# A change to a kernel

A Trainium2 kernel in raw Bass. Each change is traced through the code before it is run; then its result is given, and at the end why.

## The inputs

From the reference program:

~~~python
D_MODEL = 1024
BATCH = 1
SEQ = 512
DEPTH = 2
DEC_BATCH = 8
DEC_SEQ = 8
PAST_LEN = 1024
PAGE_SIZE = 128
N_META = 16
N_BRANCH = 4
BRANCH_W = 256
D_FF = 2816
CONV_C = 256
CONV_K = 31
RET_HEADS = 4
RET_DK = 64
RET_DV = 64
GLA_HEADS = 4
GLA_DK = 32
GLA_DV = 64
GLA_RANK = 16
GLA_TAU = 16.0
DIFF_HEADS = 4
DIFF_HD = 32
DIFF_VD = 2 * DIFF_HD
REL_BUCKETS = 32
REL_MAX_DIST = 128
CHUNK = 128
Q_BLOCK = 128
ROPE_BASE = 10000.0
EPS = 1e-6
IN_SIZES = (CONV_C, CONV_C,
            RET_HEADS * RET_DK, RET_HEADS * RET_DK, RET_HEADS * RET_DV, RET_HEADS * RET_DV,
            GLA_HEADS * GLA_DK, GLA_HEADS * GLA_DK, GLA_HEADS * GLA_DV, GLA_HEADS * GLA_DV, GLA_RANK,
            DIFF_HEADS * 2 * DIFF_HD, DIFF_HEADS * 2 * DIFF_HD, DIFF_HEADS * DIFF_VD,
            N_BRANCH * D_MODEL)
N_IN = sum(IN_SIZES)
kernel_name = "hybrid_gated_branch_decoder_step"
~~~

The reference program's inputs, by name, type and shape:

~~~text
x_prompt: float32 [1, 512, 1024]
x_sample: float32 [8, 8, 1024]
cache_k: float32 [2, 80, 128, 4, 64]
cache_v: float32 [2, 80, 128, 4, 64]
page_table: int32 [8, 8]
state_ret: float32 [2, 8, 4, 64, 64]
state_gla: float32 [2, 8, 4, 32, 64]
state_conv: float32 [2, 8, 30, 256]
meta_tokens: float32 [16, 1024]
rel_bias: float32 [32, 4]
norm_ffn1: float32 [2, 1024]
ffn1_gate: float32 [2, 1024, 2816]
ffn1_up: float32 [2, 1024, 2816]
ffn1_down: float32 [2, 2816, 1024]
norm_mix: float32 [2, 1024]
w_in: float32 [2, 1024, 7184]
b_in: float32 [2, 7184]
conv_w: float32 [2, 31, 256]
conv_b: float32 [2, 256]
conv_ln_g: float32 [2, 256]
conv_ln_b: float32 [2, 256]
ret_gn: float32 [2, 4, 64]
gla_alpha_w: float32 [2, 16, 128]
gla_alpha_b: float32 [2, 128]
gla_gn: float32 [2, 4, 64]
q_norm: float32 [2, 32]
k_norm: float32 [2, 32]
lam_q1: float32 [2, 32]
lam_k1: float32 [2, 32]
lam_q2: float32 [2, 32]
lam_k2: float32 [2, 32]
diff_subln: float32 [2, 64]
w_branch: float32 [2, 4, 256, 1024]
w_out: float32 [2, 1024, 1024]
norm_ffn2: float32 [2, 1024]
ffn2_gate: float32 [2, 1024, 2816]
ffn2_up: float32 [2, 1024, 2816]
ffn2_down: float32 [2, 2816, 1024]
~~~

## The kernel

This version passes the check below. Parts that the changes do not touch are left out, as marked.

~~~python
from contextlib import ExitStack
import math
import numpy as np
import concourse.bass as bass
from concourse import mybir
F32 = mybir.dt.float32
F32R = mybir.dt.float32r
U32 = mybir.dt.uint32
I32 = mybir.dt.int32
ALU = mybir.AluOpType
ACT = mybir.ActivationFunctionType
AX_X = mybir.AxisListType.X
ds = bass.ds
P = 128
D, FF, DEPTH = 1024, 2816, 2
KD, KF = D // P, FF // P
NB, NT = 8, 8
META, SEQ = 16, 512
TS = NB * NT
T = TS + META + SEQ
HALF = T // 2
LP = META + SEQ
PAST, PAGE = 1024, 128
PAGES = PAST // PAGE
POOL = NB * PAGES * 5 // 4
H = 4
CK = 31
EPS = 1e-6
ATT_SCALE = 32 ** -0.5
NEG = -1e30
RING = 4
WINDOWS = 5
# ... lines 33 to 44 left out
DQ, DK, RQ, RK, GQ, GK, RG, GR, CG, CA = 0, 2, 4, 6, 8, 9, 10, 12, 14, 16
NZ = len(Z_COLS)
# ... lines 47 to 49 left out
P_GB = P_ZB + NZ + 1
P_CW = P_GB + 32
P_CB, P_LG, P_LB = P_CW + 2 * CK, P_CW + 2 * CK + 2, P_CW + 2 * CK + 4
P_RGN, P_GGN = P_LB + 2, P_LB + 4
P_AB, P_SUB, P_QN, P_KN = P_GGN + 2, P_GGN + 3, P_GGN + 4, P_GGN + 5
P_LI, P_LI1 = P_KN + 1, P_KN + 2
P_LAM = P_KN + 3
P_AW = P_LAM + 4
NP_ = P_AW + P
CONSTS = 6
REL = PAST + NT
RL = REL + 127
SKEW = P - 1 + LP
GAMMA = [1.0 - 2.0 ** (-5 - h) for h in range(H)]
# ... lines 64 to 71 stand in the diff
    return sum(m <= n for m, _ in level_items)
def level_start(b):
    return 0 if b <= NT else TS if b <= META else TS + META
def split_cols(ap):
    return ap.rearrange("p (h t) -> p h t", h=2)
def build(nc, h_in, wstream, wlow, params, vbias, cache_k, cache_v, page_table, st_ret, st_gla,
# ... lines 78 to 80 left out
    scratch = nc.dram_tensor("bias_rows", (16, RL), F32).ap()
    skewed = nc.dram_tensor("bias_skewed", (P * (H * SKEW + 1),), F32).ap()
    with ExitStack() as ctx:
        def sem(name):
            return ctx.enter_context(nc.semaphore(name))
        at = -(-nc.sbuf_base // 32) * 32
        def place(name, shape, dt, offset):
            return nc.alloc_sbuf_tensor_at(name, shape, dt, offset=offset)
        def keep(name, shape, dt=F32):
            nonlocal at
            t = place(name, shape, dt, at)
            at += -(-4 * int(np.prod(shape[1:])) // 32) * 32
            return t
# ... lines 94 to 97 left out
        w_hi = keep("w_hi", [P, RING, 8, P], F32R)
        w_lo = keep("w_lo", [P, RING, 8, P], F32R)
        arena = at
        hid_hi = keep("hid_hi", [P, KF, T], F32R)
        hid_lo = keep("hid_lo", [P, KF, T], F32R)
        tmp = keep("tmp", [P, 2, T])
# ... lines 104 to 110 stand in the diff
        coef = keep("coef", [P, 8])
        hb = keep("hb", [P, 32])
        small = keep("small", [P, 2, 6])
        pages = keep("pages", [1, NB * PAGES], I32)
        assert at <= nc.sbuf_usable_end, at
        TB = 4 * T
        Z = place("Z", [P, NZ, T], F32, arena)
        V = place("V", [P, WINDOWS, 768], F32, arena + NZ * TB)
        od = place("od", [P, 2, T], F32, arena + NZ * TB + 15360)
        work = arena + NZ * TB + 15360 + 2 * TB
        GL = V[96:112, 0, 0:T]
        def area(name, shape, offset, dt=F32):
# ... lines 123 to 129 stand in the diff
        low_lo = area("low_lo", [P, 8, P], 40960, F32R)
        vb = area("vb", [P, 768], 45056)
        s_bias = area("s_bias", [P, PAST + NT], 32768)
        new_bias = area("new_bias", [P, 4, TS], 36896)
        new_mask = area("new_mask", [P, 4, TS], 37920)
        qbd = area("qbd", [P, 2, NB, 32], 38944)
# ... lines 136 to 169 left out
        g_ss = area("g_ss", [P, NB, 256], 39552)
        aw = area("aw", [P, P], 47744)
        g_seqs = area("g_seqs", [P, NB], 48256)
        g_ql = Z[:, 0:2, :]
# ... lines 174 to 191 stand in the diff
        d_acc = place("d_acc", [P, 2, T], F32, arena + (2 * KD + 4) * TB)
        assert (2 * KD + 6) * TB <= NZ * TB + 15360
        ps = ctx.enter_context(nc.psum_tensor("ps", [P, 8, 512], F32))
        def pair(p):
            return ps[:, 2 * p:2 * p + 2, 0:HALF]
# ... lines 197 to 210 left out
        normed = sem("normed")
# ... lines 212 to 219 left out
        phases_entered = sem("phases_entered")
# ... lines 221 to 224 left out
        def msem(name):
            cleared.append(sem(name))
            return cleared[-1]
        v_products, v_ready, z_ready = msem("v_products"), msem("v_ready"), msem("z_ready")
        low_loaded, low_high, low_split, low_product = (msem(n) for n in ("low_loaded", "low_high", "low_split", "low_product"))
        vector_chain, scalar_chain = msem("vector_chain"), msem("scalar_chain")
        vb_loaded, attn_tables_loaded, lam_ready = msem("vb_loaded"), msem("attn_tables_loaded"), msem("lam_ready")
        lam_products, lam_sums, lam_exps = msem("lam_products"), msem("lam_sums"), msem("lam_exps")
        keys_loaded = [msem(f"keys_loaded_{i}") for i in range(2)]
        values_loaded = [msem(f"values_loaded_{i}") for i in range(2)]
        qk_squared, qk_summed, qk_root, qk_normed = (msem(n) for n in ("qk_squared", "qk_summed", "qk_root", "qk_normed"))
        queries_placed = msem("queries_placed")
        sample_scores, sample_max, sample_exp, sample_scaled, sample_turned, sample_pt, sample_pv, sample_copied, sample_placed = (
            msem("sample_" + n) for n in ("scores", "max", "exp", "scaled", "turned", "pt", "pv", "copied", "placed"))
        prompt_bias_loaded = msem("prompt_bias_loaded")
        prompt_scores, prompt_max, prompt_exp, prompt_attn, prompt_turned, prompt_pt, prompt_pv, prompt_evac = (
# ... lines 241 to 247 left out
        alpha_product, alpha_log, gla_summed, gla_exp_b, gla_diff, gla_exp_last, gla_scaled, gla_blocks, gla_keys = (
            msem(n) for n in ("alpha_product", "alpha_log", "gla_summed", "gla_exp_b", "gla_diff", "gla_exp_last",
                              "gla_scaled", "gla_blocks", "gla_keys"))
        lvl_diff, lvl_exp, lvl_ready, lvl_scores, lvl_taken = (msem("level_" + n) for n in ("diff", "exp", "ready", "scores", "taken"))
        gla_mixed, gla_evac, gla_update, gla_state, gla_spread, gla_s_update, gla_s_state = (
            msem("gla_" + n) for n in ("mixed", "evac", "update", "state", "spread", "s_update", "s_state"))
# ... lines 254 to 271 stand in the diff
        block = ctx.enter_context(nc.Block())
        @block.sync
        def _(sp):
            def load_unit(quad, slot):
                sp.wait_ge(weights_low, 4 * quad + slot + 1)
                sp.dma_start(w_raw[:, slot, :, :], wstream[ds(4 * quad + slot, 1)].rearrange("a p (k m) -> (a p) k m", k=8)
                             ).then_inc(weights_loaded[slot], 16)
            def load_quads(l, first, count):
# ... lines 280 to 292 stand in the diff
            sp.wait_ge(consts_loaded, 16 * CONSTS)
            with sp.Fori(0, DEPTH) as l:
                load_quads(l, 1, U_MIX // RING)
                sp.wait_ge(mixers_open, l + 1)
                sp.sem_inc(phases_entered, 1)
# ... lines 298 to 308 stand in the diff
            sp.wait_ge(residual_added, 4 + 24 * DEPTH)
            sp.dma_start(y_out, hT[:, :, :]).then_inc(y_stored, 16)
            sp.wait_ge(y_stored, 16)
            for s in range(RING):
                sp.wait_ge(weights_loaded[s], 16 * (DEPTH * QUADS + 1))
        @block.gpsimd
        def _(pl):
# ... lines 316 to 329 left out
            pl.sem_inc(mixers_open, 1)
            with pl.Fori(0, DEPTH) as l:
                pl.wait_ge(mixers_open, l + 1)
                pl.sem_inc(phases_entered, 1)
                pl.wait_ge(x_ready, l * 24 + 16)
# ... lines 335 to 340 stand in the diff
                    src = bass.AP(tensor=scratch.tensor, offset=scratch.offset + NT - 1 - t,
                                  ap=[[RL, 16], [1, PAST + NT]])
                    pl.dma_start(s_bias[t:P - NT + t + 1:NT, :], src).then_inc(attn_tables_loaded, 16)
                pl.dma_start(new_mask[:, :, :], c_newmask).then_inc(attn_tables_loaded, 16)
                pl.wait_ge(qk_normed, 4)
# ... lines 346 to 351 stand in the diff
                pl.wait_ge(sample_placed, 4)
# ... lines 353 to 359 left out
                pl.dma_start(ss[:, :, :, :], st_ret[ds(l, 1)].rearrange("a p j b n -> (a p) j b n")).then_inc(ret_tables_loaded, 16)
                pl.wait_ge(ret_state, WINDOWS)
# ... lines 362 to 368 stand in the diff
                pl.dma_start(g_ss[:, :, :], st_gla[ds(l, 1)].rearrange("a p b n -> (a p) b n")).then_inc(gla_tables_loaded, 16)
                pl.dma_start(g_seqs[0:TS, :], c_seq).then_inc(gla_tables_loaded, 16)
                pl.dma_start(aw[96:112, :], params[ds(l, 1), 0:16, P_AW:P_AW + P].rearrange("a p n -> (a p) n")).then_inc(gla_tables_loaded, 16)
                pl.wait_ge(gla_state, WINDOWS)
# ... lines 373 to 387 stand in the diff
                pl.wait_ge(mixers_left, 4 * (l + 1))
                pl.sem_inc(phases_entered, 1)
                pl.dma_reset(range(nums[0], nums[-1] + 1))
                pl.sem_clear(range(nums[0], nums[-1] + 1))
                pl.sem_inc(mixers_open, 1)
# ... lines 393 to 397 left out
        def _(act):
# ... lines 399 to 436 left out
            def link(ins):
                chain[0] += 1
                ins.then_inc(scalar_chain, 1)
                act.wait_ge(scalar_chain, chain[0])
# ... lines 441 to 454 left out
            def attention_sample():
                for t in range(4 + 1):
                    if t < 4:
# ... lines 458 to 460 left out
                        act.activation(n_sq[:, t % 2, :], Z[:, t, :], ACT.Square).then_inc(qk_squared, 1)
                    if t >= 1:
                        act.wait_ge(qk_summed, t)
                        if t >= 3:
                            act.wait_ge(qk_normed, t - 2)
# ... lines 466 to 471 stand in the diff
                    act.wait_ge(sample_turned, p + 1)
                    act.activation(s_turn[:, 0:8, :], ps[:, 3:5, :].rearrange("p b (s r) -> p (b s) r", s=4), ACT.Copy).then_inc(sample_pt, 1)
                    act.activation(s_turn[0:TS, 8, :], ps[0:TS, 5, 0:P], ACT.Copy).then_inc(sample_pt, 1)
                    act.wait_ge(sample_pv, p + 1)
                    act.activation(s_out[:, :], ps[:, 6, 0:P], ACT.Copy).then_inc(sample_copied, 1)
            def prompt_steps():
                return [(j, h) for j in range(WINDOWS) for h in range(H)]
            def attention_prompt():
                def exps(x):
# ... lines 481 to 483 left out
                    for i in range(2):
                        act.activation(p_prob[0:n, x % 2, i, 0:ns], p_prob[0:n, x % 2, i, 0:ns], ACT.Exp,
                                       bias=small[0:n, x % 2, i:i + 1], accum_out=small[0:n, x % 2, 2 + i:3 + i]).then_inc(prompt_exp, 1)
# ... lines 487 to 512 left out
            def gla():
# ... lines 514 to 526 left out
                for n, b in enumerate(LEVELS):
# ... lines 528 to 530 left out
                    act.activation(view[:, :, 0:b // 2], view[:, :, 0:b // 2], ACT.Exp, scale=-1.0).then_inc(lvl_exp, 1)
                    act.activation(view[:, :, b // 2:b], view[:, :, b // 2:b], ACT.Exp).then_inc(lvl_exp, 1)
                for w in range(WINDOWS):
                    c0, n = window(w)
# ... lines 535 to 574 stand in the diff
                        for n in range(5):
# ... lines 576 to 596 left out
            with act.Fori(0, DEPTH) as l:
# ... lines 598 to 602 left out
                attention_sample()
# ... lines 604 to 610 stand in the diff
                residual(l, 8, U_OUT, 1)
# ... lines 612 to 615 left out
        def _(pe):
# ... lines 617 to 629 left out
            def sum_tile(p, mat, tile, start=True, stop=True):
                for half in range(2):
                    mm = pe.matmul(ps[:, 2 * p + half, 0:HALF], mat, tile[:, half * HALF:(half + 1) * HALF], start=start, stop=stop)
                return mm
# ... lines 634 to 685 left out
            def attention_sample():
# ... lines 687 to 695 left out
                for p in range(4):
                    if p:
                        pe.wait_ge(sample_max, p)
                    for b2 in range(2):
                        pe.wait_ge(keys_loaded[b2], 16 * PAGES * (p + 1))
                        for j in range(2):
# ... lines 702 to 708 stand in the diff
                    for s in range(8):
# ... lines 710 to 712 left out
                    for b2 in range(2):
                        pe.wait_ge(values_loaded[b2], 16 * PAGES * (p + 1))
                        for j in range(2):
                            r0 = 64 * b2 + 32 * j
# ... lines 717 to 818 left out
            def gla():
# ... lines 820 to 847 left out
                for w in range(WINDOWS):
# ... lines 849 to 866 left out
                    r0, rows = (64, META) if w == 0 else (0, P)
                    pe.matmul(ps[:, 4 + w % 2, 0:256], g_kt[r0:r0 + rows, w, :], V[r0:r0 + rows, w, 256:512], start=True, stop=True).then_inc(gla_update, 1)
                pe.wait_ge(gla_spread, 1)
                for q in range(4):
                    mm = pe.matmul(ps[:, q, :], g_kt[0:TS, 0, :], g_vm[0:TS, 2 * q:2 * q + 2, :], start=True, stop=True)
# ... lines 872 to 895 stand in the diff
                        for n in range(5):
# ... lines 897 to 899 left out
                            if n < 4:
# ... lines 901 to 906 stand in the diff
                                    last.then_inc(*((branch_products, 1) if b < 3 else (units_multiplied, 1)))
                pe.wait_ge(merged_ready, KD)
                pe.drain().then_inc(mixers_left, 1)
            pe.sem_inc(units_multiplied, RING)
# ... lines 911 to 936 left out
        def _(v):
            def split_low(quad, slot):
                v.wait_ge(weights_high, 4 * quad + slot + 1)
                v.tensor_tensor(w_lo[:, slot, :, :], w_raw[:, slot, :, :], w_hi[:, slot, :, :].bitcast(F32), ALU.subtract).then_inc(weights_low, 1)
            def unit_done(quad, slot):
                v.wait_ge(units_multiplied, 4 * quad + slot + 1 + RING)
            def norm(l, i):
                w = l * 3 + i
# ... lines 945 to 951 stand in the diff
                    v.wait_ge(x_high, 8 * w + k + 1)
                    v.wait_ge(normed, 8 * w + k + 1)
                    v.tensor_tensor(x_lo[:, k, :], fresh[k % 3], x_hi[:, k, :].bitcast(F32), ALU.subtract).then_inc(x_ready, 1)
# ... lines 955 to 993 left out
            def link(ins):
                chain[0] += 1
                ins.then_inc(vector_chain, 1)
                v.wait_ge(vector_chain, chain[0])
# ... lines 998 to 1018 left out
            def attention_sample():
# ... lines 1020 to 1028 left out
                link(v.tensor_tensor(coef[:, 4:5], coef[:, 4:5], prm[:, P_LI:P_LI + 1], ALU.subtract))
                v.scalar_tensor_tensor(coef[:, 5:6], coef[:, 1:2], coef[:, 4:5], coef[:, 0:1], ALU.mult, ALU.add)
                link(v.memset(qbd[:, :, :, :], 0.0))
                v.wait_ge(qk_normed, 4)
                for j in range(2):
                    for g in range(4):
# ... lines 1035 to 1044 stand in the diff
                        v.wait_ge(sample_turned, p)
                    link(v.tensor_tensor_reduce(out=s_prob[:, 0:PAST], in0=ps[:, 0:2, :].rearrange("p b c -> p (b c)"), in1=s_bias[:, 0:PAST],
                                                scale=ATT_SCALE, scalar=-3e38, op0=ALU.add, op1=ALU.max, accum_out=coef[:, 7:8]))
                    link(v.tensor_tensor_reduce(out=s_prob[:, PAST:PAST + TS], in0=ps[:, 2, 0:TS], in1=new_bias[:, p, :],
                                                scale=ATT_SCALE, scalar=coef[:, 7:8], op0=ALU.add, op1=ALU.max, accum_out=coef[:, 6:7]))
                    v.tensor_scalar(coef[:, 6:7], coef[:, 6:7], -1.0, None, ALU.mult).then_inc(sample_max, 1)
                    v.wait_ge(sample_exp, p + 1)
# ... lines 1052 to 1057 stand in the diff
                        for j in range(2):
# ... lines 1059 to 1064 stand in the diff
                    j, h = steps[x]
# ... lines 1066 to 1071 left out
                    for i in range(2):
                        src = ps[0:n, 2 * i:2 * i + 2, :].rearrange("p b c -> p (b c)")[:, 0:ns]
                        ins = v.tensor_tensor_reduce(out=p_prob[0:n, x % 2, i, 0:ns], in0=src, in1=p_bias[0:n, h, LP - P - t0:LP - P - t0 + ns],
                                                     scale=ATT_SCALE, scalar=-3e38, op0=ALU.add, op1=ALU.max, accum_out=small[0:n, x % 2, 4 + i:5 + i])
# ... lines 1076 to 1146 left out
            def gla():
# ... lines 1148 to 1208 left out
                for w in range(WINDOWS):
# ... lines 1210 to 1214 left out
                    for h in range(H):
                        block_ = g_st[32 * h:32 * h + 32, 64 * h:64 * h + 64]
                        ins = v.scalar_tensor_tensor(block_, block_, g_eb[32 * h:32 * h + 32, last:last + 1],
# ... lines 1218 to 1221 left out
                for h in range(H):
                    block_ = g_ss[32 * h:32 * h + 32, :, 64 * h:64 * h + 64]
                    decay = g_eb[32 * h:32 * h + 32, 0:TS].rearrange("p (b t) -> p b t", b=NB)[:, :, NT - 1:NT].to_broadcast([32, NB, 64])
                    ins = v.tensor_tensor(block_, block_, decay, ALU.mult)
                link(ins)
                v.wait_ge(gla_s_update, 1)
                for h in range(H):
                    block_ = g_ss[32 * h:32 * h + 32, :, 64 * h:64 * h + 64]
# ... lines 1230 to 1302 stand in the diff
                        for n in range(4):
# ... lines 1304 to 1341 left out
            with v.Fori(0, DEPTH) as l:
# ... lines 1343 to 1347 left out
                attention_sample()
# ... lines 1349 to 1355 stand in the diff
                residual(l, 8, U_OUT, 1, 1.0)
# ... lines 1357 to 1406 left out
    ones = np.stack([(b[:, None] == b[None, :]) for b in block_of], axis=1).astype(f)
# ... lines 1408 to 1410 left out
    part = row // 8 % 2
    coef = np.stack([part == 0, part == 1], axis=1).astype(f)
# ... lines 1413 to 1433 left out
    low = np.zeros((DEPTH, P, 8, P), f)
    prm = np.zeros((DEPTH + 1, P, NP_), f)
# ... lines 1436 to 1525 left out
~~~

## The check

Each version is built for the chip and then run in the instruction-level simulator with its race detector on. The run must end, and the outputs must be finite and agree with the reference within bounds. A version can fail by a data race, a semaphore race, a deadlock, NaN or inf, wrong values, a read of memory that it has not written, or a refusal by the build. The simulator fills memory that was never written with NaN and refuses most reads of bytes that still belong to an earlier tile. The race detector takes semaphore waits and drains, with what follows from them, as order. Queue order serves between TensorE's matmuls and transposes, except in the row-tile case below; on another engine it does not order a compute instruction's write after an earlier compute instruction's read, whatever the distance. It also counts as data races, when nothing orders them, two engines on one PSUM bank and 32-partition quadrant, reads included; two matmuls from different row tiles of one tiling mode into one bank and quadrant; and two Pool instructions in which different Q7 cores both read or both write the same 16 partitions, the cores being counted from each operand's start partition. A wait on an engine's compute instruction covers its earlier compute instructions. Most reads of SBUF or PSUM bytes last written under another tensor's name are refused, padding included.

## Change 1, to the kernel above

~~~diff
--- before.py
+++ after.py
@@ -64,8 +64,6 @@
 LEVELS = (128, 64, 32, 16, 8, 4, 2)
 def window(w):
     return (0, TS + META) if w == 0 else (TS + META + P * (w - 1), P)
-def centered_before(i):
-    return i // 2
 level_items = [(n, w) for n in range(len(LEVELS) + 1) for w in range(WINDOWS)
                if w or n == 0 or LEVELS[n - 1] <= META]
 def items_through(n):
@@ -104,7 +102,8 @@
         gu = keep("gu", [P, 2, T])
         arena_end = at
         fresh = (gu[:, 0, :], gu[:, 1, :], tmp[:, 1, :])
-        ssum = keep("ssum", [P, T])
+        sum_room = at
+        ssum = keep("ssum", [P, 2 * NB * (CK - 1 + NT)])[:, 0:T]
         prm = keep("prm", [P, NP_ - P])
         ones = keep("ones", [P, 3, P])
         ident = keep("ident", [P, P])
@@ -123,7 +122,7 @@
             size = 4 * int(np.prod(shape[1:]))
             assert offset % 32 == 0 and work + offset + size <= arena_end, (name, offset, size)
             return place(name, shape, dt, work + offset)
-        kpage = area("kpage", [P, 2, PAGES, 2, P], 0)
+        kpage = area("kpage", [P, 2, PAGES, 2 * P], 0)
         vpage = area("vpage", [P, 2, PAGES, 256], 16384)
         low_raw = area("low_raw", [P, 8, P], 32768)
         low_hi = area("low_hi", [P, 8, P], 36864, F32R)
@@ -174,18 +173,19 @@
         g_kl = Z[:, 2:4, :]
         g_b = Z[:, RK, :]
         g_eb = Z[:, RK + 1, :]
-        UE_S = NB * 38
-        ue = area("ue", [P, 2, UE_S + 30 + LP], 0)
-        hn_sq = area("hn_sq", [P, 2, T], 40992)
-        hn_root = area("hn_root", [P, 2, T], 36256)
+        ue_s = place("ue_s", [P, 2, NB, CK - 1 + NT], F32, sum_room)
+        ue_p = Z[:, CA:CA + 2, 0:CK - 1 + LP]
+        glu = area("glu", [P, 2, T], 40992)
+        hn_root = area("hn_root", [P, 4, T], 0)
+        hn_sq = area("hn_sq", [P, 4, T], 12032)
         TG = 0
         branch_tiles = [Z[:, CG, :], Z[:, CG + 1, :], Z[:, RQ, :], Z[:, RQ + 1, :],
                         Z[:, GQ, :], Z[:, GQ + 1, :], od[:, 0, :], od[:, 1, :]]
         rb = place("rb", [33, 16], F32, arena)
         bucket = place("bucket", [33, RL], F32, arena + 64)
         brow = place("brow", [16, RL], F32, arena + 4736)
-        br_hi = area("br_hi", [P, 8, T], 0, F32R)
-        br_lo = area("br_lo", [P, 8, T], 18944, F32R)
+        br_hi = area("br_hi", [P, 8, T], 12032, F32R)
+        br_lo = area("br_lo", [P, 8, T], 30976, F32R)
         m_hi = place("m_hi", [P, KD, T], F32R, arena)
         m_lo = place("m_lo", [P, KD, T], F32R, arena + KD * TB)
         d_sg = place("d_sg", [P, 4, T], F32, arena + 2 * KD * TB)
@@ -254,18 +254,18 @@
         conv_loaded, conv_tanh, conv_gated, conv_rows, conv_done = (msem("conv_" + n) for n in ("loaded", "tanh", "gated", "rows", "done"))
         hn_summed, hn_centered, hn_squared, hn_totalled, hn_root_ready, hn_normed = (
             msem("head_norm_" + n) for n in ("mean", "centered", "squared", "totalled", "root", "normed"))
+        conv_steps, silu_ready = msem("conv_steps"), msem("silu_ready")
         act_tanh, br_ready, br_high, br_split = msem("branch_tanh"), msem("branch_ready"), msem("branch_high"), msem("branch_split")
         mixers_stored = msem("mixers_stored")
         gate_tanh, branch_products, branch_taken, merged_steps, merged_high, merged_ready = (
             msem(n) for n in ("gate_tanh", "branch_products", "branch_taken", "merged_steps", "merged_high", "merged_ready"))
         nums = [s.num for s in cleared]
         assert nums == list(range(nums[0], nums[0] + len(nums)))
-        HEAD_NORMS = (
-            (od, 0, None, 1, 64, False, False),
-            (Z, RQ, P_RGN, 1, 64, True, False),
-            (Z, GQ, P_GGN, 1, 64, False, False),
-            (Z, CG, P_LG, 0, 256, True, True),
-        )
+        od_tiles, gla_tiles, ret_tiles, conv_tiles = ([(branch_tiles[n + i], c + i) for i in range(2)]
+                                                      for n, c in ((6, 0), (4, P_GGN), (2, P_RGN), (0, P_LG)))
+        HEAD_NORMS = ((3, 64, od_tiles[0:1]), (0, 64, od_tiles[1:2]), (1, 64, gla_tiles[0:1]), (2, 64, gla_tiles[1:2]),
+                      (3, 64, ret_tiles[0:1]), (0, 64, ret_tiles[1:2]), (1, 256, conv_tiles))
+        FINISHED = (6, 7, 4, 5, 2, 3, 0, 1)
         MIXER_STORES = 10
         POOL_LOADS = ((vb_loaded, 1), (low_loaded, 1), (attn_tables_loaded, 9), (prompt_bias_loaded, 1),
                       (ret_tables_loaded, 8), (gla_tables_loaded, 6), (conv_loaded, 2))
@@ -280,13 +280,10 @@
                 with sp.Fori(0, count) as i:
                     for s in range(RING):
                         load_unit(l * QUADS + first + i, s)
-            def load_pages(l, b):
+            def load_pages(l, b, cache, room, loaded):
                 for pg in range(PAGES):
                     page = sp.value_load(pages[0:1, b * PAGES + pg:b * PAGES + pg + 1], min_val=0, max_val=POOL - 1)
-                    sp.dma_start(kpage[:, b % 2, pg, :, :], cache_k[ds(l * POOL + page, 1)].rearrange("a p (j s) -> (a p) j s", j=2)
-                                 ).then_inc(keys_loaded[b % 2], 16)
-                    sp.dma_start(vpage[:, b % 2, pg, :], cache_v[ds(l * POOL + page, 1)].rearrange("a p n -> (a p) n")
-                                 ).then_inc(values_loaded[b % 2], 16)
+                    sp.dma_start(room[:, b % 2, pg, :], cache[ds(l * POOL + page, 1)].rearrange("a p n -> (a p) n")).then_inc(loaded[b % 2], 16)
             sp.dma_start(hT[:, :, :], h_in).then_inc(h_loaded, 16)
             for s in range(RING):
                 sp.dma_start(w_raw[:, s, :, :], wstream[s].rearrange("p (k m) -> p k m", k=8)).then_inc(weights_loaded[s], 16)
@@ -298,11 +295,17 @@
                 sp.wait_ge(x_ready, l * 24 + 16)
                 sp.sem_inc(phases_entered, 1)
                 for b in range(2):
-                    load_pages(l, b)
+                    load_pages(l, b, cache_k, kpage, keys_loaded)
+                for b in range(2):
+                    load_pages(l, b, cache_v, vpage, values_loaded)
                 load_quads(l, 1 + U_MIX // RING, (U_GATES - U_MIX) // RING)
-                for b in range(2, NB):
-                    sp.wait_ge(sample_pv, b // 2)
-                    load_pages(l, b)
+                for p in range(1, 4):
+                    sp.wait_ge(sample_scores, p)
+                    for b in (2 * p, 2 * p + 1):
+                        load_pages(l, b, cache_k, kpage, keys_loaded)
+                    sp.wait_ge(sample_pv, p)
+                    for b in (2 * p, 2 * p + 1):
+                        load_pages(l, b, cache_v, vpage, values_loaded)
                 sp.wait_ge(sample_pv, 4)
                 sp.sem_inc(mixers_left, 1)
                 load_quads(l, 1 + U_GATES // RING, (UNITS - U_GATES) // RING)
@@ -335,6 +338,9 @@
                 pl.sem_inc(phases_entered, 1)
                 pl.dma_start(vb[:, :], vbias[ds(l, 1)].to_broadcast([P, 768])).then_inc(vb_loaded, 16)
                 pl.dma_start(low_raw[:, :, :], wlow[ds(l, 1)].rearrange("a p (k m) -> (a p) k m", k=8)).then_inc(low_loaded, 16)
+                for j in range(2):
+                    pl.dma_start(ue_s[:, j, :, 0:CK - 1],
+                                 st_conv[ds(l, 1), :, j:j + 1].rearrange("a p j b r -> (a p) (j b) r")).then_inc(conv_loaded, 16)
                 pl.wait_ge(z_ready, NZ + 1)
                 pl.wait_ge(v_ready, 15)
                 for t in range(NT):
@@ -346,6 +352,12 @@
                 pl.dma_start(k_out[ds(l, 1)].rearrange("a p j t -> (a p) j t"), Z[:, DK:DK + 2, :]).then_inc(mixers_stored, 16)
                 pl.dma_start(v_out[ds(l, 1), 0:80, 0:1].rearrange("a p w n -> (a p) (w n)"), V[0:80, 0, 512:768]).then_inc(mixers_stored, 16)
                 pl.dma_start(v_out[ds(l, 1), :, 1:WINDOWS].rearrange("a p w n -> (a p) w n"), V[:, 1:WINDOWS, 512:768]).then_inc(mixers_stored, 16)
+                pl.wait_ge(conv_rows, 4)
+                pl.wait_ge(conv_gated, 3)
+                pl.dma_start(conv_out[ds(l, 1)].rearrange("a p j r -> (a p) j r"), ue_p[:, :, LP:LP + CK - 1]).then_inc(mixers_stored, 16)
+                for j in range(2):
+                    pl.dma_start(convs_out[ds(l, 1), :, j:j + 1].rearrange("a p j b r -> (a p) (j b) r"),
+                                 ue_s[:, j, :, NT:NT + CK - 1]).then_inc(mixers_stored, 16)
                 pl.wait_ge(sample_scores, 4)
                 src = bass.AP(tensor=skewed.tensor, offset=skewed.offset + P - 1, ap=[[H * SKEW, P], [SKEW, H], [1, LP]])
                 pl.dma_start(p_bias[:, :, :], src).then_inc(prompt_bias_loaded, 16)
@@ -362,7 +374,7 @@
                 pl.dma_start(ret_out[ds(l, 1)].rearrange("a p j n -> (a p) j n"), rst[:, :, :]).then_inc(mixers_stored, 16)
                 pl.wait_ge(ret_s_state, 1)
                 pl.dma_start(rets_out[ds(l, 1)].rearrange("a p j b n -> (a p) j b n"), ss[:, :, :, :]).then_inc(mixers_stored, 16)
-                pl.wait_ge(mixers_stored, 16 * 5)
+                pl.wait_ge(mixers_stored, 16 * (MIXER_STORES - 2))
                 pl.dma_start(reset[:, :], c_reset).then_inc(gla_tables_loaded, 16)
                 pl.dma_start(lvl[:, :, :], c_lvl).then_inc(gla_tables_loaded, 16)
                 pl.dma_start(lvl0[0:80, :, :], c_lvl0).then_inc(gla_tables_loaded, 16)
@@ -373,15 +385,6 @@
                 pl.dma_start(gla_out[ds(l, 1)].rearrange("a p n -> (a p) n"), g_st[:, :]).then_inc(mixers_stored, 16)
                 pl.wait_ge(gla_s_state, 1)
                 pl.dma_start(glas_out[ds(l, 1)].rearrange("a p b n -> (a p) b n"), g_ss[:, :, :]).then_inc(mixers_stored, 16)
-                pl.wait_ge(mixers_stored, 16 * 7)
-                for j in range(2):
-                    pl.dma_start(ue[:, j, 0:UE_S].rearrange("p (b r) -> p b r", r=38)[:, :, 0:30],
-                                 st_conv[ds(l, 1), :, j:j + 1].rearrange("a p j b r -> (a p) (j b) r")).then_inc(conv_loaded, 16)
-                pl.wait_ge(conv_rows, 4)
-                pl.dma_start(conv_out[ds(l, 1)].rearrange("a p j r -> (a p) j r"), ue[:, :, UE_S + LP:UE_S + LP + 30]).then_inc(mixers_stored, 16)
-                for j in range(2):
-                    pl.dma_start(convs_out[ds(l, 1), :, j:j + 1].rearrange("a p j b r -> (a p) (j b) r"),
-                                 ue[:, j, 0:UE_S].rearrange("p (b r) -> p b r", r=38)[:, :, 8:38]).then_inc(mixers_stored, 16)
                 pl.wait_ge(mixers_stored, 16 * MIXER_STORES)
                 for loaded, count in POOL_LOADS:
                     pl.wait_ge(loaded, 16 * count)
@@ -466,6 +469,14 @@
                         act.activation(split_cols(n_root[:, (t - 1) % 2, :]), pair((t - 1) % 2), ACT.Sqrt, bias=EPS, scale=1.0 / 32).then_inc(qk_root, 1)
                 act.wait_ge(lam_sums, 1)
                 act.activation(coef[:, 2:4], ps[:, 7, 0:2], ACT.Exp).then_inc(lam_exps, 1)
+                for j in range(2):
+                    act.activation(Z[:, CG + j, :], Z[:, CG + j, :], ACT.Tanh, scale=0.5).then_inc(conv_tanh, 1)
+                for j in range(2):
+                    act.wait_ge(conv_loaded, 32)
+                    act.wait_ge(conv_gated, j + 1)
+                    act.activation(ue_s[:, j, :, CK - 1:CK - 1 + NT], glu[:, j, 0:TS].rearrange("p (b t) -> p b t", b=NB),
+                                   ACT.Copy, scale=0.5).then_inc(conv_rows, 1)
+                    act.activation(ue_p[:, j, CK - 1:CK - 1 + LP], glu[:, j, TS:T], ACT.Copy, scale=0.5).then_inc(conv_rows, 1)
                 for p in range(4):
                     act.wait_ge(sample_max, p + 1)
                     act.activation(s_prob[:, :], s_prob[:, :], ACT.Exp, bias=coef[:, 6:7], accum_out=coef[:, 7:8]).then_inc(sample_exp, 1)
@@ -535,40 +546,39 @@
                     act.wait_ge(gla_mixed, w + 1)
                     act.activation(Z[:, GQ:GQ + 2, c0:c0 + n], ps[:, 6 + w % 2, 0:256].rearrange("p (j c) -> p j c", j=2)[:, :, 0:n],
                                    ACT.Copy).then_inc(gla_evac, 1)
-            def conv():
-                for j in range(2):
-                    act.activation(Z[:, CG + j, :], Z[:, CG + j, :], ACT.Tanh, scale=0.5).then_inc(conv_tanh, 1)
-                for j in range(2):
-                    act.wait_ge(conv_loaded, 32)
-                    act.wait_ge(conv_gated, j + 2)
-                    act.activation(ue[:, j, 0:UE_S].rearrange("p (b r) -> p b r", r=38)[:, :, 30:38],
-                                   Z[:, CA + j, 0:TS].rearrange("p (b t) -> p b t", b=NB), ACT.Copy, scale=0.5).then_inc(conv_rows, 1)
-                    act.activation(ue[:, j, UE_S + 30:UE_S + 30 + LP], Z[:, CA + j, TS:T], ACT.Copy, scale=0.5).then_inc(conv_rows, 1)
             def head_norms():
-                for i, (src, c, gain, o, width, center, shared) in enumerate(HEAD_NORMS):
-                    for j in range(2):
-                        act.wait_ge(hn_centered, 2 * i + j + 1)
-                        if i:
-                            act.wait_ge(hn_totalled, 2 * i)
-                        act.activation(hn_sq[:, j, :], src[:, c + j, :], ACT.Square).then_inc(hn_squared, 1)
-                    for j in range(2):
-                        act.wait_ge(hn_totalled, 2 * i + j + 1)
-                        if i:
-                            act.wait_ge(hn_normed, 2 * i)
-                        act.activation(split_cols(hn_root[:, j, :]), pair(2 + j), ACT.Sqrt, bias=EPS, scale=1.0 / width).then_inc(hn_root_ready, 1)
-            def branches():
-                act.wait_ge(hn_normed, 8)
+                act.wait_ge(lvl_scores, len(level_items))
                 for n, c in enumerate((RG, RG + 1, GR, GR + 1)):
                     act.activation(Z[:, TG + n, :], Z[:, c, :], ACT.Tanh, scale=0.5).then_inc(act_tanh, 1)
-                act.wait_ge(conv_done, 2)
-                for n in range(2):
-                    act.activation(hn_root[:, n, :], Z[:, CG + n, :], ACT.Tanh, scale=0.5).then_inc(act_tanh, 1)
+                def square(i, tile):
+                    act.activation(hn_sq[:, i % 4, :], tile, ACT.Square).then_inc(hn_squared, 1)
+                def root(i):
+                    banks, width, tiles = HEAD_NORMS[i]
+                    act.wait_ge(hn_totalled, i + 1)
+                    act.activation(split_cols(hn_root[:, i % 4, :]), pair(banks), ACT.Sqrt, bias=EPS, scale=1.0 / width).then_inc(hn_root_ready, 1)
+                act.wait_ge(prompt_evac, 10)
+                act.wait_ge(gla_evac, WINDOWS)
+                for i in range(4):
+                    square(i, HEAD_NORMS[i][2][0][0])
+                for i in range(4):
+                    root(i)
+                for i, tile in enumerate((2, 3, 0, 1)):
+                    act.wait_ge(hn_centered, i + 1)
+                    square(4 + i, branch_tiles[tile])
+                for i in range(4, 7):
+                    act.wait_ge(hn_normed, i - 3)
+                    root(i)
+            def branches():
                 act.wait_ge(mixers_stored, 16 * MIXER_STORES)
-                for n, t in enumerate(branch_tiles):
-                    act.wait_ge(br_ready, 6)
-                    act.activation(br_hi[:, n, :], t, ACT.Copy).then_inc(br_high, 1)
+                for n, b in enumerate(FINISHED):
+                    if n == 4:
+                        act.wait_ge(conv_done, 2)
+                        for i in range(2):
+                            act.activation(hn_root[:, i, :], Z[:, CG + i, :], ACT.Tanh, scale=0.5).then_inc(act_tanh, 1)
+                    act.wait_ge(hn_normed, 7)
+                    act.wait_ge(br_ready, n + 1)
+                    act.activation(br_hi[:, b, :], branch_tiles[b], ACT.Copy).then_inc(br_high, 1)
             def gates(l):
-                act.wait_ge(br_split, 8)
                 with act.Fori(0, 2) as i:
                     for mm in range(4):
                         m = i * 4 + mm
@@ -604,7 +614,6 @@
                 attention_prompt()
                 retention()
                 gla()
-                conv()
                 head_norms()
                 branches()
                 gates(l)
@@ -702,7 +711,7 @@
                             r0 = 64 * b2 + 32 * j
                             q = qbd[:, j, 2 * p + b2, :]
                             for half in range(2):
-                                pe.matmul(ps[r0:r0 + 32, half, :], q, kpage[:, b2, 4 * half:4 * half + 4, j, :], start=True, stop=True)
+                                pe.matmul(ps[r0:r0 + 32, half, :], q, kpage[:, b2, 4 * half:4 * half + 4, P * j:P * j + P], start=True, stop=True)
                             mm = pe.matmul(ps[r0:r0 + 32, 2, 0:TS], q, Z[:, DK + j, 0:TS], start=True, stop=True)
                     mm.then_inc(sample_scores, 1)
                     pe.wait_ge(sample_scaled, p + 1)
@@ -872,24 +881,25 @@
                 mm.then_inc(gla_s_update, 1)
             def head_norms():
                 pe.wait_ge(gla_s_state, 1)
-                for i, (src, c, gain, o, width, center, shared) in enumerate(HEAD_NORMS):
-                    if center:
-                        if i == 3:
-                            pe.wait_ge(conv_done, 1)
-                        pe.wait_ge(hn_normed, 2 * i)
-                        for j in range(2):
-                            for n, t in enumerate((0, 1) if shared else (j,)):
-                                mm = sum_tile(j, ones[:, o, :], src[:, c + t, :], start=n == 0, stop=n == shared)
-                        mm.then_inc(hn_summed, 1)
-                    pe.wait_ge(hn_squared, 2 * i + 2)
-                    if i:
-                        pe.wait_ge(hn_root_ready, 2 * i)
-                    for j in range(2):
-                        for n, t in enumerate((0, 1) if shared else (j,)):
-                            mm = sum_tile(2 + j, ones[:, o, :], hn_sq[:, t, :], start=n == 0, stop=n == shared)
-                        mm.then_inc(hn_totalled, 1)
+                pe.wait_ge(gla_evac, WINDOWS)
+                pe.wait_ge(conv_done, 1)
+                for j in range(2):
+                    sum_tile(j, ones[:, 1, :], branch_tiles[2 + j]).then_inc(hn_summed, 1)
+                for j in range(2):
+                    mm = sum_tile(2, ones[:, 0, :], branch_tiles[j], start=j == 0, stop=j == 1)
+                mm.then_inc(hn_summed, 1)
+                for i, (banks, width, tiles) in enumerate(HEAD_NORMS):
+                    pe.wait_ge(hn_squared, i + len(tiles))
+                    if 1 <= i < 4:
+                        pe.wait_ge(hn_centered, (1, 2, 4)[i - 1])
+                    if i >= 4:
+                        pe.wait_ge(hn_root_ready, i - 3)
+                    for n in range(len(tiles)):
+                        mm = sum_tile(banks, ones[:, 0 if width == 256 else 1, :], hn_sq[:, (i + n) % 4, :], start=n == 0, stop=n == len(tiles) - 1)
+                    mm.then_inc(hn_totalled, 1)
             def gates(l):
-                pe.wait_ge(br_split, 8)
+                pe.wait_ge(hn_root_ready, 7)
+                pe.sem_inc(phases_entered, 1)
                 with pe.Fori(0, 2) as i:
                     for mm_ in range(4):
                         m = i * 4 + mm_
@@ -901,6 +911,7 @@
                                 pe.wait_ge(branch_taken, m * 4 + n + 1)
                                 products(n, slot, (0, 8), 0, x_hi, x_lo).then_inc(units_multiplied, 1)
                             else:
+                                pe.wait_ge(br_split, 8)
                                 for b in range(4):
                                     pe.wait_ge(gate_tanh, m * 4 + b + 1)
                                     last = products(b, slot, (2 * b, 2 * b + 2), 2 * b, br_hi, br_lo)
@@ -945,7 +956,8 @@
                 v.wait_ge(root_ready, w + 1)
                 if i == 0:
                     v.wait_ge(params_loaded, 16 * (l + 1))
-                v.memset(ssum[:, :], 0.0)
+                if i != 1:
+                    v.memset(ssum[:, :], 0.0)
                 v.reciprocal(tmp[:, 0, :], tmp[:, 0, :]).then_inc(inverse_ready, 1)
                 v.wait_ge(inverse_ready, w + 1)
                 def low(k):
@@ -1035,10 +1047,12 @@
                         ins = v.tensor_copy(qbd[32 * g:32 * g + 32, j, :, 8 * g:8 * g + 8],
                                             Z[32 * g:32 * g + 32, DQ + j, 0:TS].rearrange("p (b t) -> p b t", b=NB))
                 ins.then_inc(queries_placed, 1)
+                conv_inputs()
                 v.wait_ge(attn_tables_loaded, 16 * 9)
                 link(v.tensor_tensor(new_bias[:, :, :].rearrange("p a (b s) -> p a b s", s=NT),
                                      new_mask[:, :, :].rearrange("p a (b s) -> p a b s", s=NT),
                                      s_bias[:, None, None, PAST:PAST + NT].to_broadcast([P, 4, NB, NT]), ALU.add))
+                v.wait_ge(conv_rows, 4)
                 for p in range(4):
                     v.wait_ge(sample_scores, p + 1)
                     if p:
@@ -1052,6 +1066,7 @@
                     link(v.reciprocal(coef[:, 7:8], coef[:, 7:8]))
                     link(v.tensor_tensor(coef[:, 7:8], coef[:, 7:8], coef[:, 5:6], ALU.mult))
                     v.tensor_scalar(s_prob[:, :], s_prob[:, :], coef[:, 7:8], None, ALU.mult).then_inc(sample_scaled, 1)
+                    conv_taps(len(taps) * p // 4, len(taps) * (p + 1) // 4)
                     v.wait_ge(sample_copied, p + 1)
                     for h2 in range(2):
                         rows = s_out[64 * h2:64 * h2 + 64, :].rearrange("p (b j r) -> p b j r", b=2, j=2)
@@ -1059,6 +1074,33 @@
                             ins = v.tensor_tensor(od[64 * h2:64 * h2 + 64, j, 2 * NT * p:2 * NT * (p + 1)].rearrange("p (b t) -> p b t", b=2),
                                                   rows[:, :, j, 16 * h2:16 * h2 + 8], rows[:, :, j, 16 * h2 + 8:16 * h2 + 16], ALU.add)
                     ins.then_inc(sample_placed, 1)
+                v.wait_ge(conv_steps, len(taps))
+                v.sem_inc(conv_done, 1)
+            taps = [(k, j, part) for k in range(CK) for j in range(2) for part in range(2)]
+            def conv_inputs():
+                for j in range(2):
+                    v.wait_ge(conv_tanh, j + 1)
+                    v.scalar_tensor_tensor(glu[:, j, :], Z[:, CG + j, :], 1.0, Z[:, CA + j, :], ALU.add, ALU.mult).then_inc(conv_gated, 1)
+                v.wait_ge(conv_gated, 2)
+                v.memset(ue_p[:, :, 0:CK - 1], 0.0).then_inc(conv_gated, 1)
+            def conv_taps(first, end):
+                if first == 0:
+                    v.wait_ge(conv_rows, 4)
+                    v.wait_ge(conv_gated, 3)
+                for n in range(first, end):
+                    k, j, part = taps[n]
+                    tap = prm[:, P_CW + CK * j + k:P_CW + CK * j + k + 1]
+                    if part:
+                        src = ue_p[:, j, k:k + LP]
+                        dst = Z[:, CG + j, TS:T]
+                    else:
+                        src = ue_s[:, j, :, k:k + NT]
+                        dst = Z[:, CG + j, 0:TS].rearrange("p (b t) -> p b t", b=NB)
+                    if k == 0:
+                        v.tensor_scalar(dst, src, tap, prm[:, P_CB + j:P_CB + j + 1], ALU.mult, ALU.add).then_inc(conv_steps, 1)
+                    else:
+                        v.wait_ge(conv_steps, n - 3)
+                        v.scalar_tensor_tensor(dst, src, tap, dst, ALU.mult, ALU.add).then_inc(conv_steps, 1)
             def attention_prompt():
                 steps = [(j, h) for j in range(WINDOWS) for h in range(H)]
                 def biased(x):
@@ -1230,73 +1272,53 @@
                     new = ps[32 * h:32 * h + 32, 0:4, :].rearrange("p q (b n) -> p (q b) n", b=2)[:, :, 64 * h:64 * h + 64]
                     ins = v.tensor_tensor(block_, block_, new, ALU.add)
                 ins.then_inc(gla_s_state, 1)
-            def conv():
-                v.wait_ge(mixers_stored, 16 * 7)
-                for j in range(2):
-                    ins = v.memset(ue[:, j, UE_S:UE_S + 30], 0.0)
-                ins.then_inc(conv_gated, 1)
-                for j in range(2):
-                    v.wait_ge(conv_tanh, j + 1)
-                    v.scalar_tensor_tensor(Z[:, CA + j, :], Z[:, CG + j, :], 1.0, Z[:, CA + j, :], ALU.add, ALU.mult).then_inc(conv_gated, 1)
-                v.wait_ge(conv_rows, 4)
-                for k in range(CK):
-                    for j in range(2):
-                        tap = prm[:, P_CW + CK * j + k:P_CW + CK * j + k + 1]
-                        for part in range(2):
-                            if part:
-                                src = ue[:, j, UE_S + k:UE_S + k + LP]
-                                dst = Z[:, CG + j, TS:T]
-                            else:
-                                src = ue[:, j, 0:UE_S].rearrange("p (b r) -> p b r", r=38)[:, :, k:k + NT]
-                                dst = Z[:, CG + j, 0:TS].rearrange("p (b t) -> p b t", b=NB)
-                            if k == 0:
-                                ins = v.tensor_scalar(dst, src, tap, prm[:, P_CB + j:P_CB + j + 1], ALU.mult, ALU.add)
-                            else:
-                                v.wait_ge(vector_chain, chain[0] - 3)
-                                ins = v.scalar_tensor_tensor(dst, src, tap, dst, ALU.mult, ALU.add)
-                            ins.then_inc(vector_chain, 1)
-                            chain[0] += 1
-                v.wait_ge(vector_chain, chain[0])
-                v.sem_inc(conv_done, 1)
             def head_norms():
-                for i, (src, c, gain, o, width, center, shared) in enumerate(HEAD_NORMS):
-                    if center:
-                        v.wait_ge(hn_summed, centered_before(i) + 1)
-                        for j in range(2):
-                            v.scalar_tensor_tensor(split_cols(src[:, c + j, :]), pair(j), -1.0 / width, split_cols(src[:, c + j, :]),
-                                                   ALU.mult, ALU.add).then_inc(hn_centered, 1)
-                        v.wait_ge(hn_centered, 2 * i + 2)
-                    else:
-                        v.wait_ge((prompt_evac, None, gla_evac)[i], (10, None, WINDOWS)[i])
-                        v.sem_inc(hn_centered, 2)
-                    if i == 0:
-                        link(v.tensor_tensor(coef[:, 6:7], prm[:, P_SUB:P_SUB + 1], prm[:, P_LI1:P_LI1 + 1], ALU.mult))
-                    for j in range(2):
-                        v.wait_ge(hn_root_ready, 2 * i + j + 1)
-                        link(v.reciprocal(hn_root[:, j, :], hn_root[:, j, :]))
-                        g = coef[:, 6:7] if gain is None else prm[:, gain + j:gain + j + 1]
-                        v.scalar_tensor_tensor(src[:, c + j, :], src[:, c + j, :], g, hn_root[:, j, :], ALU.mult, ALU.mult).then_inc(hn_normed, 1)
-            def branches():
-                v.wait_ge(hn_normed, 8)
+                v.wait_ge(conv_steps, len(taps))
+                for i, (tile, banks, width) in enumerate(((2, 0, 64), (3, 1, 64), (0, 2, 256), (1, 2, 256))):
+                    v.wait_ge(hn_summed, min(i, 2) + 1)
+                    x = split_cols(branch_tiles[tile])
+                    v.scalar_tensor_tensor(x, pair(banks), -1.0 / width, x, ALU.mult, ALU.add).then_inc(hn_centered, 1)
+                for n, c in enumerate((RG, RG + 1, GR, GR + 1)):
+                    v.wait_ge(act_tanh, n + 1)
+                    v.scalar_tensor_tensor(Z[:, c, :], Z[:, TG + n, :], 1.0, Z[:, c, :], ALU.add, ALU.mult).then_inc(silu_ready, 1)
+                v.tensor_tensor(coef[:, 6:7], prm[:, P_SUB:P_SUB + 1], prm[:, P_LI1:P_LI1 + 1], ALU.mult).then_inc(silu_ready, 1)
+                v.wait_ge(silu_ready, 5)
+                v.wait_ge(hn_centered, 4)
+                def normed(i):
+                    v.wait_ge(hn_root_ready, i + 1)
+                    link(v.reciprocal(hn_root[:, i % 4, :], hn_root[:, i % 4, :]))
+                    for tile, c in HEAD_NORMS[i][2]:
+                        gain = coef[:, 6:7] if i < 2 else prm[:, c:c + 1]
+                        ins = v.scalar_tensor_tensor(tile, tile, gain, hn_root[:, i % 4, :], ALU.mult, ALU.mult)
+                    ins.then_inc(hn_normed, 1)
+                for i in range(7):
+                    normed(i)
+                v.wait_ge(hn_normed, 7)
                 for j in range(2):
                     ins = v.tensor_scalar(Z[:, CG + j, :], Z[:, CG + j, :], prm[:, P_LB + j:P_LB + j + 1], None, ALU.add)
                 ins.then_inc(conv_done, 1)
-                for n, c in enumerate((RG, RG + 1, GR, GR + 1)):
-                    v.wait_ge(act_tanh, n + 1)
-                    link(v.scalar_tensor_tensor(Z[:, c, :], Z[:, TG + n, :], 1.0, Z[:, c, :], ALU.add, ALU.mult))
-                    out = branch_tiles[2 + n]
-                    v.scalar_tensor_tensor(out, Z[:, c, :], 0.5, out, ALU.mult, ALU.mult).then_inc(br_ready, 1)
-                v.wait_ge(conv_done, 2)
+                v.sem_inc(br_ready, 2)
+                for b, c in ((4, GR), (5, GR + 1), (2, RG), (3, RG + 1)):
+                    v.scalar_tensor_tensor(branch_tiles[b], Z[:, c, :], 0.5, branch_tiles[b], ALU.mult, ALU.mult).then_inc(br_ready, 1)
+            def branches():
+                def low(n):
+                    b = FINISHED[n]
+                    v.wait_ge(br_high, n + 1)
+                    v.tensor_tensor(br_lo[:, b, :], branch_tiles[b], br_hi[:, b, :].bitcast(F32), ALU.subtract).then_inc(br_split, 1)
+                v.wait_ge(br_ready, 6)
+                for n in range(4):
+                    low(n)
                 for n in range(2):
                     v.wait_ge(act_tanh, 5 + n)
                     link(v.tensor_scalar(hn_root[:, n, :], hn_root[:, n, :], 1.0, 0.5, ALU.add, ALU.mult))
                     v.tensor_tensor(branch_tiles[n], branch_tiles[n], hn_root[:, n, :], ALU.mult).then_inc(br_ready, 1)
-                v.wait_ge(br_ready, 6)
-                for n, t in enumerate(branch_tiles):
-                    v.wait_ge(br_high, n + 1)
-                    v.tensor_tensor(br_lo[:, n, :], t, br_hi[:, n, :].bitcast(F32), ALU.subtract).then_inc(br_split, 1)
+                v.wait_ge(br_ready, 8)
+                for n in range(4, 8):
+                    low(n)
             def gates(l):
                 v.sem_inc(branch_taken, 4)
+                v.wait_ge(mixers_stored, 16 * MIXER_STORES)
+                v.memset(ssum[:, :], 0.0)
                 with v.Fori(0, 2) as i:
                     for mm in range(4):
                         m = i * 4 + mm
@@ -1349,7 +1371,6 @@
                 attention_prompt()
                 retention()
                 gla()
-                conv()
                 head_norms()
                 branches()
                 gates(l)
~~~

### Trace

1. Hunks in order.
 - `centered_before` goes.
 - `ssum` becomes the first 592 of 608 columns at `sum_room`. `ue_s` shares those bytes.
 - `kpage` is reshaped. `ue_p` becomes a view of `Z[16:18]`. `glu` sits at 40992, `hn_root` at 0, `hn_sq` at 12032, `br_hi` at 12032, `br_lo` at 30976.
 - `conv_steps` and `silu_ready` are added. `HEAD_NORMS` has seven entries, and `FINISHED` is new.
 - SP loads keys after `sample_scores` and values after `sample_pv`.
 - Pool loads the convolution state early and stores it early, and its store counts change.
 - ACT and Vector run the convolution inside `attention_sample`. The head norms use all four PSUM pairs.
 - PE gates wait `hn_root_ready` 7, then `br_split` 8 later. The `ssum` memset of norm 1 moves to `gates`.

2. Sizes. TB = 2368. `ue_s` is 2·8·38·4 = 2432 bytes, exactly the new `ssum` allocation, so growth is 64 bytes. The arena is 48·2368 = 113664 and work starts at 18·2368+15360+4736 = 62720, leaving 50944. `br_hi` covers 12032–30976 and `br_lo` 30976–49920. `hn_root` ends at 9472, `hn_sq` at 21504, `glu` at 45728. All starts are multiples of 32, so the `area` assert holds.

3. Pages. The first loads give each key semaphore 8·16 = 128, matching `16 * PAGES * (p + 1)` at p = 0. At p = 1 SP waits `sample_scores` 1, attached to PE's last score matmul, before overwriting `kpage`; `vpage` waits `sample_pv` 1. At p = 3 it waits 3 and 3, and the totals reach 512. PE needs values p−1 before scores p+1, and SP issues them in that order, so there is no cycle. The slice `P * j:P * j + P` picks the same columns as the old j axis.

4. Can `ue_s` collide with `ssum`? Pool loads it after `x_ready, l * 24 + 16`. That follows norm 1's root, hence PE's read of `ssum`, and norm 1 skips its memset. The second use ends with `v.wait_ge(mixers_stored, 16 * MIXER_STORES)` before `v.memset(ssum...)`; the tap reads are covered by `conv_steps` 124 and the ACT writes by `conv_rows` 4. The output residual then adds into zeros written under the `ssum` name.

5. Convolution inputs. ACT issues tanh on `Z[14:16]` after `lam_sums`. By then it has also waited `qk_normed` 2, a Vector instruction; who evacuates Z is left out. Vector writes `glu[j]` (`conv_gated` 1, 2), and ACT waits `j + 1` before overwriting `Z[CA + j]`. Vector waits 2, then zeroes columns 0–29 (3). ACT fills columns 30–557, which cover the store's 528–557. `conv_loaded` 32 is the full count of two DMAs, as the Trainium skill's DMA page requires.

6. Does `glu` destroy something live? `qbd` ends at 40992, where `glu` begins. `low_lo` and `vb` lie under it. Vector's own `vb` reads precede `qk_normed` 4, which Vector waited for, and PE's low product precedes its head sums. If a sample buffer such as `s_prob` lies there (its line is left out), `v.wait_ge(conv_rows, 4)` before the p loop puts ACT's last `glu` read first.

7. Taps. There are 124, cut 0–31, 31–62, 62–93, 93–124. Tap n = 4 (k = 1) waits `conv_steps` 1, so tap 0, its own destination, is complete. Tap 62 waits 59 and covers tap 58; tap 123 waits 120 and covers 119. The Vector page warns that the drain does not make a same-engine read-after-write safe, and this wait supplies the order. First taps overwrite tanh after `conv_gated` 3, past both `glu` reads.

8. Does early storing hang Pool? It waits `conv_rows` 4 and `conv_gated` 3. Both precede `sample_scores` consumption on Vector, and the nine attention tables were issued earlier. Stores count 3+3+2 = 8 before the GLA tables, `MIXER_STORES - 2`, then 2 more: 160.

9. Head-norm PSUM. PE waits `gla_s_state` 1 and `gla_evac` 5, then sums ret into pairs 0 and 1 and conv into pair 2. Vector centers at `hn_summed` 1, 2, 3, 3. Totals: i=0 uses pair 3; i=1 pair 0 after `hn_centered` 1; i=2 pair 1 after 2; i=3 pair 2 after 4, both reads done. i=4 pair 3 after root 1, i=5 pair 0 after root 2, i=6 pair 1 after root 3. No two engines share a bank without a wait between them.

10. Head-norm slots. Squares 0–3 go to slots 0–3. Squares 4–7 follow ACT's waits on `hn_totalled` 4 and take tiles 2, 3, 0, 1. For i=6 PE waits `hn_squared` 8 and reads slots 2 and 3, the conv tiles. Roots 4, 5, 6 reuse slots 0, 1, 2 after `hn_normed` 1, 2, 3. Vector's centering precedes its `act_tanh` waits, and ACT issued those tanh before squares, so no circle forms. Gains: i<2 uses `coef[6]`, ordered by `silu_ready` 5; the rest use P_GGN, P_RGN and P_LG as before.

11. Early overwrites. Tanh fills `Z[0:4]` after all `lvl_scores`, with `gla()` on ACT finished. `hn_sq` is written when PE may still read `g_kt` and `g_vm` for the state updates; their offsets are left out. `hn_root` waits for a total, hence `gla_s_state`, but not for the store of `g_st`, whose offset is also left out. `g_ss` at 39552–47744 is clear of both. This stays an unseen risk, not a shown fault.

12. Branches. `br_ready` gets 2, then 3–6 for tiles 4, 5, 2, 3, matching `FINISHED`. ACT's n=4 needs 5 and follows `conv_done` 2; tiles 0 and 1 give 7 and 8. Vector's first four lows need only `br_high` 1–4. ACT tanh into `hn_root` slots 0 and 1 comes after `hn_normed` 7. `br_hi` over `hn_sq` follows `hn_totalled` 7, and `br_lo` over `g_ss` follows `mixers_stored` 160 through `br_high`.

13. Gates. `hn_root_ready` 7 frees every pair. PE starts x products after `branch_taken`, and `br_split` 8 stands before the first `br_hi` read. ACT lost its `br_split` wait. `d_sg` covers TB 16–20, outside the branch tiles at 14–15. `m_hi` over Z 4–5 depends on merged results, Vector instructions later than every `low`; the exact wait is left out. `phases_entered` shows no printed waiter and is not cleared. The two new semaphores lie inside the contiguous cleared range.

14. Every printed ring, bank and count closes. The riskiest new access is `ue_s` on `ssum`'s bytes, closed by `mixers_stored` 160 before the memset and `x_ready` before the load. The residual doubt is the unseen offsets under `hn_sq` and `hn_root`, which would show as a data race. The forecast is a pass.

Verdict before the run: it passes the check (chance of passing: 75 in 100).

### Result

The version passed the check.

## Why change 1 passed

A near version failed with a data race:

~~~text
RaceCondition: Single-core race (core 0)
READ(vb_75) without proper synchronization with prior op WRITE(ue_117) that updates conv_loaded to 32, but this READ only waited on conv_loaded >= 0. The prior op is SDMA packets on SWDGE queue 0 (qPoolDynamic) engines 0,1,2,3,4,5,6,7,8,9,10,11,12,13,14,15 (#12 on engine 0).
[cut]
~~~

From that version to this one (the hunks that bear on the fault; 3 others are left out):

~~~diff
--- before.py
+++ after.py
@@ -105,5 +103,6 @@
         arena_end = at
         fresh = (gu[:, 0, :], gu[:, 1, :], tmp[:, 1, :])
-        ssum = keep("ssum", [P, T])
+        sum_room = at
+        ssum = keep("ssum", [P, 2 * NB * (CK - 1 + NT)])[:, 0:T]
         prm = keep("prm", [P, NP_ - P])
         ones = keep("ones", [P, 3, P])
@@ -175,6 +174,7 @@
         g_b = Z[:, RK, :]
         g_eb = Z[:, RK + 1, :]
-        UE_S = NB * 38
-        ue = place("ue", [P, 2, UE_S + 30 + LP], F32, arena + 2 * KF * TB)
+        ue_s = place("ue_s", [P, 2, NB, CK - 1 + NT], F32, sum_room)
+        ue_p = Z[:, CA:CA + 2, 0:CK - 1 + LP]
+        glu = area("glu", [P, 2, T], 40992)
         hn_root = area("hn_root", [P, 4, T], 0)
         hn_sq = area("hn_sq", [P, 4, T], 12032)
@@ -340,5 +340,5 @@
                 pl.dma_start(low_raw[:, :, :], wlow[ds(l, 1)].rearrange("a p (k m) -> (a p) k m", k=8)).then_inc(low_loaded, 16)
                 for j in range(2):
-                    pl.dma_start(ue[:, j, 0:UE_S].rearrange("p (b r) -> p b r", r=38)[:, :, 0:30],
+                    pl.dma_start(ue_s[:, j, :, 0:CK - 1],
                                  st_conv[ds(l, 1), :, j:j + 1].rearrange("a p j b r -> (a p) (j b) r")).then_inc(conv_loaded, 16)
                 pl.wait_ge(z_ready, NZ + 1)
@@ -473,8 +474,8 @@
                 for j in range(2):
                     act.wait_ge(conv_loaded, 32)
-                    act.wait_ge(conv_gated, j + 2)
-                    act.activation(ue[:, j, 0:UE_S].rearrange("p (b r) -> p b r", r=38)[:, :, 30:38],
-                                   Z[:, CA + j, 0:TS].rearrange("p (b t) -> p b t", b=NB), ACT.Copy, scale=0.5).then_inc(conv_rows, 1)
-                    act.activation(ue[:, j, UE_S + 30:UE_S + 30 + LP], Z[:, CA + j, TS:T], ACT.Copy, scale=0.5).then_inc(conv_rows, 1)
+                    act.wait_ge(conv_gated, j + 1)
+                    act.activation(ue_s[:, j, :, CK - 1:CK - 1 + NT], glu[:, j, 0:TS].rearrange("p (b t) -> p b t", b=NB),
+                                   ACT.Copy, scale=0.5).then_inc(conv_rows, 1)
+                    act.activation(ue_p[:, j, CK - 1:CK - 1 + LP], glu[:, j, TS:T], ACT.Copy, scale=0.5).then_inc(conv_rows, 1)
                 for p in range(4):
                     act.wait_ge(sample_max, p + 1)
@@ -956,5 +957,6 @@
                 if i == 0:
                     v.wait_ge(params_loaded, 16 * (l + 1))
-                v.memset(ssum[:, :], 0.0)
+                if i != 1:
+                    v.memset(ssum[:, :], 0.0)
                 v.reciprocal(tmp[:, 0, :], tmp[:, 0, :]).then_inc(inverse_ready, 1)
                 v.wait_ge(inverse_ready, w + 1)
@@ -1077,20 +1080,20 @@
             def conv_inputs():
                 for j in range(2):
-                    ins = v.memset(ue[:, j, UE_S:UE_S + 30], 0.0)
-                ins.then_inc(conv_gated, 1)
-                for j in range(2):
                     v.wait_ge(conv_tanh, j + 1)
-                    v.scalar_tensor_tensor(Z[:, CA + j, :], Z[:, CG + j, :], 1.0, Z[:, CA + j, :], ALU.add, ALU.mult).then_inc(conv_gated, 1)
+                    v.scalar_tensor_tensor(glu[:, j, :], Z[:, CG + j, :], 1.0, Z[:, CA + j, :], ALU.add, ALU.mult).then_inc(conv_gated, 1)
+                v.wait_ge(conv_gated, 2)
+                v.memset(ue_p[:, :, 0:CK - 1], 0.0).then_inc(conv_gated, 1)
             def conv_taps(first, end):
                 if first == 0:
                     v.wait_ge(conv_rows, 4)
+                    v.wait_ge(conv_gated, 3)
                 for n in range(first, end):
                     k, j, part = taps[n]
                     tap = prm[:, P_CW + CK * j + k:P_CW + CK * j + k + 1]
                     if part:
-                        src = ue[:, j, UE_S + k:UE_S + k + LP]
+                        src = ue_p[:, j, k:k + LP]
                         dst = Z[:, CG + j, TS:T]
                     else:
-                        src = ue[:, j, 0:UE_S].rearrange("p (b r) -> p b r", r=38)[:, :, k:k + NT]
+                        src = ue_s[:, j, :, k:k + NT]
                         dst = Z[:, CG + j, 0:TS].rearrange("p (b t) -> p b t", b=NB)
                     if k == 0:
@@ -1315,4 +1318,6 @@
             def gates(l):
                 v.sem_inc(branch_taken, 4)
+                v.wait_ge(mixers_stored, 16 * MIXER_STORES)
+                v.memset(ssum[:, :], 0.0)
                 with v.Fori(0, 2) as i:
                     for mm in range(4):
~~~

The easiest thing to break is the early Pool load of the convolution state. It is issued right after the `vb` and `low_raw` loads, gated only by `mixers_open, l + 1` and `x_ready, l * 24 + 16`, so its destination must be free by then.

In the near version `ue` stood at `arena + 2 * KF * TB`, bytes 104192–111088 of the arena. Its j = 1 half starts at 107640 and its state rows end by 108856. `vb` stands at 62720 + 45056 = 107776, up to 110848. The message names the write that brings `conv_loaded` to 32, the second load, against a read of `vb`; that is the j = 1 load. The reader had waited on `conv_loaded >= 0`.

Here `ue_s` lies at `sum_room`, outside the arena. `ssum` shares those bytes, so `if i != 1:` drops the memset of norm 1, and `gates` zeroes `ssum` only after `v.wait_ge(mixers_stored, 16 * MIXER_STORES)`. `glu`, at 103712–108448, still crosses `vb`, but Vector writes it, after `v.wait_ge(qk_normed, 4)`, and a wait on an engine's compute instruction covers its earlier compute instructions. The deciding rule, from the message and the stated check, is that a DMA write needs semaphore waits or drains, or what follows from them, between it and a compute instruction's access of the same bytes.

The trace in hindsight. The forecast was right. Step 4 decided it: `ue_s` is loaded behind `x_ready`, norm 1 no longer zeroes `ssum`, and the later memset waits for 160. Step 6 closed the remaining overlap with `vb`, the tensor named in the near version's message. Step 4 rested on the unseen readers of `ssum`, step 6 on the unseen lines of the `vb` reads and of `s_prob`, step 11 on the offsets of `g_kt`, `g_vm` and `g_st`, and step 13 on the unseen wait before `m_hi`. The pass settles those doubts for the simulator's detector; a chip run is not run.

To carry over. When a DMA load is moved earlier, add up its destination in bytes against every tensor placed over the same arena that is live at the new time, and find the wait that orders each of them; where it now shares an accumulator's bytes, also find where that accumulator is zeroed again.
